# A change to a kernel

A Trainium2 kernel in Tile. Each change is traced through the code before it is run; then its result is given, and at the end why.

## The inputs

From the reference program:

~~~python
D_MODEL = 1024
BATCH = 1
SEQ = 2048
DEPTH = 1
MIX_WIDTH = D_MODEL
SB_WIDTH = D_MODEL // 2
SB_HEADS = 8
SB_HEAD_DIM = SB_WIDTH // SB_HEADS
POOL_WIDTH = MIX_WIDTH - SB_WIDTH
POOL_WINDOWS = (2, 4, 8, 16)
POOL_GROUPS = len(POOL_WINDOWS)
POOL_GROUP_DIM = POOL_WIDTH // POOL_GROUPS
IN_WIDTH = 3 * SB_WIDTH + POOL_WIDTH
D_FF = -(-8 * D_MODEL // (3 * 256)) * 256
Q_BLOCK = 128
N_MOD = 6
EPS = 1e-6
kernel_name = "hybrid_stickbreak_pool_block"
_drawn_inputs = setup_inputs
def setup_inputs(seed: int = 0) -> dict:
    key = jax.random.key(seed)
    ks = jax.random.split(key, 16)
    f32 = jnp.float32
    def nrm(k, shape, fan_in):
        return jax.random.normal(k, shape, f32) * fan_in ** -0.5
    def gain(k):
        return 1.0 + 0.05 * jax.random.normal(k, (DEPTH, D_MODEL), f32)
    return {
        "x": jax.random.normal(ks[0], (BATCH, SEQ, D_MODEL), f32),
        "c": jax.random.normal(ks[1], (BATCH, D_MODEL), f32),
        "w_cond": nrm(ks[2], (DEPTH, D_MODEL, N_MOD * D_MODEL), D_MODEL),
        "b_cond": 0.01 * jax.random.normal(ks[3], (DEPTH, N_MOD * D_MODEL), f32),
        "g_mix_pre": gain(ks[4]),
        "g_mix_post": gain(ks[5]),
        "w_in": nrm(ks[6], (DEPTH, D_MODEL, IN_WIDTH), D_MODEL),
        "w_pool": nrm(ks[7], (DEPTH, POOL_GROUPS, POOL_GROUP_DIM, POOL_GROUP_DIM), POOL_GROUP_DIM),
        "pool_scale": 1.0 + 0.1 * jax.random.normal(ks[8], (DEPTH, POOL_WIDTH), f32),
        "w_out": nrm(ks[9], (DEPTH, MIX_WIDTH, D_MODEL), MIX_WIDTH),
        "g_ffn_pre": gain(ks[10]),
        "g_ffn_post": gain(ks[11]),
        "w_gate": nrm(ks[12], (DEPTH, D_MODEL, D_FF), D_MODEL),
        "w_up": nrm(ks[13], (DEPTH, D_MODEL, D_FF), D_MODEL),
        "w_down": nrm(ks[14], (DEPTH, D_FF, D_MODEL), D_FF),
    }
def setup_inputs(seed=0):
    import zlib
    import numpy as np
    out = dict(_drawn_inputs(seed))
    spreads = {}
    factors = {'b_cond': 3.724}
    for name, (base, spread) in spreads.items():
        noise = np.random.default_rng([zlib.crc32(name.encode()), seed]).standard_normal(out[name].shape)
        drawn = base * np.exp(spread * noise) if base else spread * noise
        out[name] = __import__('jax').numpy.asarray(drawn.astype(out[name].dtype))
    for name, factor in factors.items():
        out[name] = (out[name] * factor).astype(out[name].dtype)
    return out
~~~

## The kernel

This version passes the check below. Parts that the changes do not touch are left out, as marked.

~~~python
import itertools
from contextlib import ExitStack
import concourse.bass as bass
import concourse.tile as tile
from concourse import mybir
from concourse.masks import make_identity
from concourse._compat import with_exitstack
F32 = mybir.dt.float32
F32R = mybir.dt.float32r
AF = mybir.ActivationFunctionType
ALU = mybir.AluOpType
ET = mybir.EngineType
PSUM = bass.MemoryType.PSUM
DRAM = bass.MemoryType.DRAM
P = 128
S = 2048
D = 1024
KC = D // P
HEADS = 8
DH = 64
SBW = 512
NG = 4
DFF = 2816
NF = DFF // P
TB = 512
NTB = S // TB
NT = S // P
EPS = 1e-6
NEG = -1e30
LAG = 2
OFF = 7
ZB, WB = 3, 2
FT = {"sr": 4, "p1": 1, "u2": 2, "u3": 2, "u4": 1, "cu": 2, "s": 6, "gs": 3, "tr": 4, "gf": 1}
PAIRS, HELD = 6, 4
RB = PAIRS - 1
@with_exitstack
def block_kernel(ctx, tc, x, c, w_cond, b_cond, g_mix_pre, g_mix_post, w_in, w_pool,
# ... lines 38 to 40 left out
    of = out[0]
    w_cond, w_in, w_out = w_cond[0], w_in[0], w_out[0]
    w_gate, w_up, w_down = w_gate[0], w_up[0], w_down[0]
    w_pool = w_pool[0]
    def raw(ap):
        return ap.bitcast(F32)
    def split(hi, lo, src, low=nc.vector):
        nc.scalar.copy(hi, src)
        low.tensor_tensor(lo, src, raw(hi), ALU.subtract)
    def rows(w):
        return w.rearrange("(kc p) n -> p kc n", p=P)
    def mm3(ps, terms, first=True, last=True):
        n = len(terms)
        for i, ((lh, ll), (rh, rl)) in enumerate(terms):
            nc.tensor.matmul(ps, lh, rh, start=first and i == 0, stop=False)
            nc.tensor.matmul(ps, lh, rl, start=False, stop=False)
            nc.tensor.matmul(ps, ll, rh, start=False, stop=last and i == n - 1)
    def open_pool(stack, name, bufs=1, side=None):
        kw = {"side": side} if side else {}
        return stack.enter_context(tc.tile_pool(name=name, bufs=bufs, reuse_waits="tile", **kw))
    dram = ctx.enter_context(tc.tile_pool(name="dram", bufs=1, space=DRAM))
    const = ctx.enter_context(tc.tile_pool(name="const", bufs=1))
    def dt(name, shape):
        return dram.tile(shape, F32, tag=name, name=name)
# ... lines 65 to 77 left out
    ident = const.tile([P, P], F32, tag="ident", name="ident")
    make_identity(nc, ident)
    mhalf = const.tile([P, 1], F32, tag="mhalf", name="mhalf")
    nc.vector.memset(mhalf, -0.5)
    mods = {n: const.tile([P, KC], F32, tag=n, name=n) for n in ("am", "bm", "af", "bf")}
    fx = None
    def ft(tag, name, shape=(P, TB)):
        return fx.tile(list(shape), F32, tag=tag, bufs=FT[tag], name=name)
    def rstd_of(pool, ss, name):
        v = pool.tile([P, 1], F32, tag="rs_v", bufs=2, name=f"{name}_v")
        nc.vector.tensor_scalar(v, ss, 1.0 / D, EPS, ALU.mult, ALU.add)
        r = pool.tile([P, 1], F32, tag="rs_r", bufs=2, name=f"{name}_r")
        nc.gpsimd.tensor_tensor(r, v, mhalf, ALU.pow)
        return r
    def modulated_t(pool, new_ps, xs, a, b, name):
        for half in range(2):
# ... lines 94 to 97 left out
            h32 = ft("tr", f"{name}_h{half}", (P, 4, P)) if pool is fx else pool.tile([P, 4, P], F32, tag="h32", bufs=4, name=f"{name}_h{half}")
# ... lines 99 to 110 left out
    psp = ctx.enter_context(tc.tile_pool(name="ps1", bufs=2, space=PSUM, reuse_waits="tile"))
# ... lines 112 to 114 left out
    def psum(tag, bufs, name):
        return psp.tile([P, TB], F32, tag=tag, bufs=bufs, name=name)
    turn = [0]
    def mm_ps(name, alone=False):
        turn[0] += 1
        return z_ps(name) if turn[0] % 2 and not alone else psum("mm", 1, name)
# ... lines 121 to 123 left out
    ident_r = c1.tile([P, P], F32R, tag="ident_r", name="ident_r")
    nc.vector.tensor_copy(ident_r, ident)
    ones = c1.tile([P, P], F32, tag="ones", name="ones")
    nc.vector.memset(ones, 1.0)
    one = ones[:, 0:1]
    ones_r = c1.tile([P, P], F32R, tag="ones_r", name="ones_r")
    nc.vector.tensor_copy(ones_r, ones)
    neg32 = c1.tile([P, P], F32, tag="neg32", name="neg32")
# ... lines 132 to 134 left out
    neg_r = c1.tile([P, P], F32R, tag="neg_r", name="neg_r")
    nc.vector.tensor_copy(neg_r, neg32)
    rcnt = c1.tile([P, 16], F32, tag="rcnt", name="rcnt")
    for j in range(16):
        nc.gpsimd.memset(rcnt[:, j:j + 1], 1.0 / (j + 1))
    colv = c1.tile([P, 68], F32, tag="colv", name="colv")
    cs = c1.tile([P, KC], F32, tag="cs", name="cs")
    halo = [c1.tile([P, 16], F32, tag=f"halo{g}", name=f"halo{g}") for g in range(NG)]
# ... lines 143 to 153 left out
    c_sb = cond.tile([P, KC], F32, tag="c", bufs=1, name="c_sb")
    nc.sync.dma_start(c_sb, c[0].rearrange("(p kc) -> p kc", p=P))
    vrows = cond.tile([P, P], F32, tag="vrows", bufs=1, name="vrows")
# ... lines 157 to 166 left out
    def cond_load(part, kc, wc):
        nc.sync.dma_start(wc, wc_rows[:, kc, part * D:(part + 1) * D])
        return wc
    def cond_step(acc, kc, wc, share=True):
        if kc == 0:
            nc.vector.tensor_scalar_mul(acc, wc, cs[:, 0:1])
        elif share and kc % 2:
            nc.scalar.mul(wc, wc, cs[:, kc:kc + 1])
            nc.gpsimd.tensor_tensor(acc, acc, wc, ALU.add)
        else:
            nc.vector.scalar_tensor_tensor(acc, wc, cs[:, kc:kc + 1], acc, ALU.mult, ALU.add)
    def new_wc(name):
        return cond.tile([P, D], F32, tag="wc", bufs=4, name=name)
    def new_acc(part):
        return cond.tile([P, D], F32, tag="acc", bufs=2, name=f"acc{part}")
    def column_part(acc, part, dst):
        ps = t_ps(f"cp{part}")
        for kc in range(KC):
            nc.tensor.matmul(ps[:, kc:kc + 1], acc[:, kc * P:(kc + 1) * P], ones[:, 0:1],
                             start=True, stop=True)
        nc.vector.tensor_tensor(dst, ps[:, 0:KC], colv[:, part * KC:(part + 1) * KC], ALU.add)
    def plus_one_times(dst, g0):
        nc.vector.scalar_tensor_tensor(dst, dst, 1.0, colv[:, g0:g0 + KC], ALU.add, ALU.mult)
    def gate_part(acc, part, g_post, dst):
        g = new_wc(f"g{part}")
        nc.sync.dma_start(g, g_post.partition_broadcast(P))
        hi, lo = (tokp.tile([P, D], F32R, tag=tag, name=f"gs{part}{tag}") for tag in ("xt", "xs"))
# ... lines 194 to 197 left out
        for half in range(2):
# ... lines 199 to 204 left out
    def cond_sums(part, acc):
        if part in (2, 5):
            b = cond.tile([1, D], F32, tag="brow", bufs=1, name=f"br{part}")
            nc.sync.dma_start(b, b_cond[0:1, part * D:(part + 1) * D])
        for kc in range(KC):
            cond_step(acc, kc, cond_load(part, kc, new_wc(f"wc{part}_{kc}")))
            if kc == 0 and part in (2, 5):
                nc.vector.tensor_tensor(acc[0:1, :], acc[0:1, :], b, ALU.add)
            yield
    def cond_end(part, acc):
        yield
        yield
        if part in (2, 5):
            yield from gate_part(acc, part, *((g_mix_post, gmd) if part == 2 else (g_ffn_post, gfd)))
        else:
            column_part(acc, part, mods["bf" if part == 3 else "af"])
            if part == 4:
                plus_one_times(mods["af"], 56)
    def rest_of_cond():
        end = iter(())
        for part in (2, 3, 4, 5):
            acc = new_acc(part)
            for _ in cond_sums(part, acc):
                next(end, None)
                yield
            end = cond_end(part, acc)
        for _ in end:
            yield
    def normed_rows(tb, j, xs=None):
        t0 = tb * TB + j * P
        xt = tokp.tile([P, D], F32, tag="xt", name=f"xt{tb}_{j}")
        ss = tokp.tile([P, 1], F32, tag="ss", name=f"ss{tb}_{j}")
        if xs is None:
            xs = tokp.tile([P, D], F32, tag="xs", name=f"xs{tb}_{j}")
# ... lines 239 to 246 left out
    def new_tokens(tb):
        pool = {0: ha, 1: hc, 2: hb, 3: ha}[tb]
        ht[tb] = (pool.tile([P, KC, TB], F32R, tag="hi", name=f"hth{tb}"),
                  pool.tile([P, KC, TB], F32R, tag="lo", name=f"htl{tb}"))
    def put_tokens(tb, j, xs):
        hi, lo = ht[tb]
        cols = slice(j * P, (j + 1) * P)
        for kcs, h32 in modulated_t(tokp, t_ps, xs, mods["am"], mods["bm"], f"x{tb}_{j}"):
            eng = nc.gpsimd if kcs.start == 0 else nc.vector
            def low(h=hi[:, kcs, cols], l=lo[:, kcs, cols], src=h32, eng=eng):
                nc.scalar.copy(h, src)
                eng.tensor_tensor(l, src, raw(h), ALU.subtract)
# ... lines 259 to 264 left out
    def token_ops(tb):
        new_tokens(tb)
        xs = normed_rows(tb, 0)
        yield
        for j in range(4):
            nxt = normed_rows(tb, j + 1) if j < 3 else None
            yield from put_tokens(tb, j, xs)
            xs = nxt
    def store_qk(tb, ps, dst, name):
        eh = wst.tile([P, TB], F32R, tag="eh", bufs=1, name=f"{name}_{tb}h")
        el = wst.tile([P, TB], F32R, tag="el", bufs=1, name=f"{name}_{tb}l")
        split(eh, el, ps)
        nc.sync.dma_start(dst[tb][0], raw(eh))
        nc.sync.dma_start(dst[tb][1], raw(el))
    def pool_ops(tb, ps, g):
        win = 2 << g
        u = up.tile([P, 16 + TB], F32, tag="u", name=f"u{g}_{tb}")
        def take():
            nc.scalar.copy(u[:, 16:], ps)
            nc.gpsimd.tensor_copy(u[:, 0:16], halo[g])
            nc.gpsimd.tensor_copy(halo[g], u[:, TB:TB + 16])
        yield take
        prev, step, ahead, n = u, 1, 1, 0
        while step < win:
            cur = up.tile([P, 16 + TB], F32, tag=f"us{n % 2}", name=f"us{g}_{tb}_{step}")
            yield lambda: (nc.gpsimd if attending else nc.vector).tensor_tensor(cur[:, ahead:], prev[:, ahead:],
                                                  prev[:, ahead - step:16 + TB - step], ALU.add)
            prev, step, ahead, n = cur, 2 * step, ahead + 2 * step, n + 1
        m = up.tile([P, TB], F32, tag="um", name=f"um{g}_{tb}")
        def mean():
            nc.vector.scalar_tensor_tensor(m, prev[:, 16:], 1.0 / win, u[:, 16:], ALU.mult, ALU.subtract)
            if tb == 0:
                first = up.tile([P, 16], F32, tag="uf", name=f"uf{g}")
                nc.vector.tensor_tensor(first[:, 0:win], prev[:, 16:16 + win], rcnt[:, 0:win], ALU.mult)
                nc.vector.tensor_tensor(m[:, 0:win], first[:, 0:win], u[:, 16:16 + win], ALU.subtract)
            nc.sync.dma_start(mtd[tb][4 + g], m)
# ... lines 301 to 303 left out
    def run_small():
        if urgent:
            urgent.pop(0)()
        elif small:
            op = next(small[0], None)
            if op is None:
                small.pop(0)
                run_small()
            else:
                op()
    base = {"q": 0, "k": SBW, "u": 3 * SBW}
    def chunk_load(chunk, th):
        kind, m = chunk
        nm = f"w{kind}{m}_{th}"
        w32 = wst.tile([P, KC, P], F32, tag="w32", name=f"{nm}_32")
        n0 = base[kind] + m * P
        nc.sync.dma_start(w32, rows(w_in)[:, :, n0:n0 + P])
        return (w32, wsp.tile([P, KC, P], F32R, tag="wh", name=f"{nm}_h"),
                wsp.tile([P, KC, P], F32R, tag="wl", name=f"{nm}_l"))
    def chunk_split(c, part):
        ks = slice(2 * part, 2 * part + 2)
        split(c[1][:, ks, :], c[2][:, ks, :], c[0][:, ks, :], nc.gpsimd)
    def pieces(th, chunks, tasks, loaded):
        loaded = dict(enumerate(loaded))
        for i, (n, tb) in enumerate(tasks):
            kind, m = chunks[n]
            hi, lo = ht[tb]
            nxt = tasks[i + 1][0] if i + 1 < len(tasks) else n
            if nxt != n and nxt not in loaded:
                loaded[nxt] = chunk_load(chunks[nxt], th)
                coming = loaded[nxt]
            else:
                coming = None
            w = loaded[n]
            ps = mm_ps(f"{kind}{m}_{tb}", attending)
            for k in range(KC):
                mm3(ps, [((w[1][:, k, :], w[2][:, k, :]), (hi[:, k, :], lo[:, k, :]))],
                    first=k == 0, last=k == KC - 1)
                if coming and k % 2 == 0:
                    chunk_split(coming, k // 2)
                if k == KC - 1:
                    if kind == "u":
                        ops = pool_ops(tb, ps, m)
                        urgent.append(next(ops))
                        small.append(ops)
                    else:
                        urgent.append(lambda a=(tb, ps, (qd if kind == "q" else kd)[m], f"{kind}{m}"): store_qk(*a))
                run_small()
                yield
            if th == 1:
                yield
    def v_pieces(wvs, pool):
        for tb in range(NTB):
            hi, lo = ht[tb]
            for j in range(4):
                ps = mm_ps(f"v{tb}_{j}")
                cols = slice(j * P, (j + 1) * P)
                for k in range(KC):
                    mm3(ps, [((hi[:, k, cols], lo[:, k, cols]), (wvs[0][:, k, :], wvs[1][:, k, :]))],
# ... lines 363 to 367 left out
    def store_v(tb, j, ps, pool):
        ve = pool.tile([P, HEADS, 2, DH], F32R, tag="ve", bufs=1, name=f"ve{tb}_{j}")
        split(ve[:, :, 0, :], ve[:, :, 1, :], ps.rearrange("p (h d) -> p h d", d=DH))
        nc.sync.dma_start(vd[tb][j * P:(j + 1) * P], raw(ve.rearrange("p h l d -> p h (l d)")))
    def drain_small():
        while small or urgent:
            run_small()
    def weave(main, sides):
        for n, _ in enumerate(main):
            for ops, first, every in sides:
                if n >= first and (n - first) % every == 0:
                    next(ops, None)
        for ops, _, _ in sides:
            for _ in ops:
                pass
    chunks = [("u", g) for g in range(NG)] + [(kind, hp) for hp in range(4) for kind in "qk"]
    early = [hb.tile([P, 4, D], F32, tag=tag, name=f"early_{tag}") for tag in ("hi", "lo")]
    for g in range(NG):
        nc.gpsimd.memset(halo[g], 0.0)
    new_tokens(0)
    turned = hc.tile([P, KC, TB], F32, tag="hi", name="turned")
    wcs = hc.tile([P, 4, D], F32, tag="lo", name="wcs")
    loaded = []
    def row_load(tb, j):
        t0 = tb * TB + j * P
        nc.sync.dma_start(early[tb][:, j, :], xf[t0:t0 + P, :])
        return early[tb][:, j, :]
    ready = [row_load(0, j) for j in range(4)]
    for j in range(4):
# ... lines 397 to 399 left out
    def turn_rows(j):
        for half in range(2):
            pt = t_ps(f"x0_{j}_pt{half}")
            for k in range(4):
                nc.tensor.transpose(pt[:, k * P:(k + 1) * P], ready[j][:, (4 * half + k) * P:(4 * half + k + 1) * P], ident)
            dst = turned[:, 4 * half:4 * half + 4, j * P:(j + 1) * P]
            src = pt.rearrange("p (k t) -> p k t", t=P)
            if half:
                nc.scalar.copy(dst, src)
            else:
                nc.vector.tensor_copy(dst, src)
    for kc in range(KC):
        if kc < 4:
# ... lines 413 to 415 left out
        for half in range(2):
# ... lines 417 to 424 left out
    row = cond.tile([1, D], F32, tag="brow", bufs=1, name="am_row")
    nc.scalar.copy(row[:, 0:TB], sums[0][0:1, :])
    nc.scalar.copy(row[:, TB:D], sums[1][0:1, :])
    ps = t_ps("am_columns")
    for kc in range(KC):
        nc.tensor.matmul(ps[:, kc:kc + 1], row[0:1, kc * P:(kc + 1) * P], ones[0:1, 0:1], start=True, stop=True)
    nc.vector.tensor_tensor(mods["am"], ps[:, 0:KC], colv[:, KC:2 * KC], ALU.add)
    plus_one_times(mods["am"], 48)
    column_part(acc0, 0, mods["bm"])
    def modulate(tb, kc, src):
        hi, lo = ht[tb]
        a, b = mods["am"][:, kc:kc + 1], mods["bm"][:, kc:kc + 1]
        h32 = tokp.tile([P, TB], F32, tag="h32", bufs=4, name=f"h{tb}_{kc}")
        nc.scalar.activation(hi[:, kc, :], src, AF.Identity, bias=b, scale=a)
        nc.vector.tensor_scalar(h32, src, a, b, ALU.mult, ALU.add)
        (nc.gpsimd, nc.vector)[kc % 2].tensor_tensor(lo[:, kc, :], h32, raw(hi[:, kc, :]), ALU.subtract)
    for kc in range(KC):
        modulate(0, kc, turned[:, kc, :])
# ... lines 443 to 459 left out
    def v_weight_ops():
        condst.close()
        pool = open_pool(pro, "wv", bufs=2, side="right")
        wvs.extend((pool, pool.tile([P, KC, SBW], F32R, tag="wvh", bufs=1, name="wvh"),
                    pool.tile([P, KC, SBW], F32R, tag="wvl", bufs=1, name="wvl")))
        for j in range(4):
            cols = slice(j * P, (j + 1) * P)
            w32 = pool.tile([P, KC, P], F32, tag="wv32", bufs=1, name=f"wv32_{j}")
            nc.sync.dma_start(w32, rows(w_in)[:, :, 2 * SBW + j * P:2 * SBW + (j + 1) * P])
            yield
            for part in range(4):
                ks = slice(2 * part, 2 * part + 2)
                split(wvs[1][:, ks, cols], wvs[2][:, ks, cols], w32[:, ks, :])
                yield
    weave(pieces(0, chunks, tasks, loaded),
          [(token1_ops(), 0, 1), (split1, 1, 1), (rest_of_cond(), 26, 3), (token_ops(2), 100, 6), (v_weight_ops(), 152, 2)])
    drain_small()
    def pool_map_ops():
        pool = wvs[0]
        p32 = pool.tile([P, KC, P], F32, tag="wv32", bufs=1, name="wp32")
        nc.sync.dma_start(p32[:, 0:NG], w_pool.rearrange("g p n -> p g n"))
        yield
        for g in range(NG):
            wp.append([pool.tile([P, P], F32R, tag=f"wp{n}{g}", bufs=1, name=f"wp{n}{g}") for n in "hl"])
# ... lines 484 to 489 left out
    def out_weight_ops():
        w32 = hc.tile([P, KC, TB], F32, tag="hi", name="wo32")
        parts = hc.tile([P, 2, 4, TB], F32R, tag="lo", name="wo_parts")
        jobs = [(k, half) for k in (4, 5, 6, 7, 0, 1, 2, 3) for half in range(2)]
        def load(i):
            k, half = jobs[i]
            nc.sync.dma_start(w32[:, i % KC], w_out[k * P:(k + 1) * P, half * TB:(half + 1) * TB])
        def store(i):
            k, half = jobs[i]
            for l in range(2):
                nc.sync.dma_start(wod[k][l][:, half * TB:(half + 1) * TB], raw(parts[:, l, i % 4]))
        for i in range(4):
            load(i)
        yield
        pss = {}
        for i in range(len(jobs) + 1):
            if i < len(jobs):
                split(parts[:, 0, i % 4], parts[:, 1, i % 4], w32[:, i % KC], (nc.gpsimd, nc.vector)[i % 2])
                if jobs[i][0] < 4:
                    store(i)
            if i + 4 < len(jobs):
                load(i + 4)
            yield
            if i in pss:
                split(parts[:, 0, (i - 1) % 4], parts[:, 1, (i - 1) % 4], pss[i])
                store(i - 1)
                yield
            if i < len(jobs) and jobs[i][0] >= 4:
                pss[i + 1] = t_ps(f"wf{i}")
                mm3(pss[i + 1], [(wp[jobs[i][0] - 4], (parts[:, 0, i % 4], parts[:, 1, i % 4]))])
# ... lines 520 to 522 left out
    def first_filler_ops():
        for part in range(4):
            chunk_split(first_filler, part)
            yield
# ... lines 527 to 532 left out
    def block_loads(h, tb):
        hp, j = h // 2, h % 2
        r = slice(j * DH, (j + 1) * DH)
        kt = qkp.tile([P, TB], F32R, tag="kt", bufs=6, name=f"kt{h}_{tb}")
        vt = att.tile([P, 4, P], F32R, tag="vt", bufs=6, name=f"vt{h}_{tb}")
        kv[h, tb] = kt, vt
        qt = qkp.tile([P, 2, TB], F32R, tag="qt", name=f"qt{h}_{tb}")
        for l in range(2):
            half = slice(l * DH, (l + 1) * DH)
            nc.sync.dma_start(raw(qt[half]), qd[hp][tb][:, r, :].rearrange("l d t -> d l t"))
            nc.sync.dma_start(raw(kt[half]), kd[hp][tb][l, r, :])
        nc.sync.dma_start(raw(vt), vd[tb][:, h, :].rearrange("(b p) e -> p b e", p=P))
        return qt
    qts, prevs, avs, wss = {}, {}, {}, {}
    scans, last_store = [], []
    def weights_step(u, i):
# ... lines 549 to 551 left out
        L = (i + 1) * P if diag else TB
# ... lines 553 to 559 left out
        sg = att.tile([P, TB], F32, tag="sg", bufs=5, name=f"sg{nm}")
# ... lines 561 to 563 left out
    def scan_step(u, i, z, sg, L, nm):
        diag = u[1] == u[2]
        pr = att.tile([P, TB + 1], F32, tag="pr", bufs=6, name=f"pr{nm}")
# ... lines 567 to 570 left out
        nc.vector.tensor_tensor_scan(pr[:, 0:L][:, ::-1], z[:, 0:L][:, ::-1], sg[:, 0:L],
                                     one if diag else prevs[i][:, 0:1], ALU.mult, ALU.bypass)
        w = att.tile([P, TB], F32, tag="w", bufs=OFF + 4, name=f"w{nm}")
        nc.gpsimd.tensor_tensor(w[:, 0:L], sg[:, 0:L], pr[:, 1:L + 1], ALU.mult)
        prevs[i] = pr
        wss.setdefault(u, []).append(w)
    def turn_step(u, b):
        h, tb, sc = u
        i0 = b if sc == tb else 0
        lo0 = i0 * P
        nm = f"{h}_{tb}_{sc}_{b}"
        wt = t_ps(f"wt{nm}")
        for i in range(i0, 4):
            nc.tensor.transpose(wt[:, i * P:(i + 1) * P], wss[u][i][:, b * P:(b + 1) * P], ident)
        wh = att.tile([P, TB], F32R, tag="wth", bufs=4, name=f"wth{nm}")
        wl = att.tile([P, TB], F32R, tag="wtl", bufs=4, name=f"wtl{nm}")
        split(wh[:, lo0:], wl[:, lo0:], wt[:, lo0:])
        return wh, wl, lo0
    def values_step(u, b, wh, wl, lo0):
        h, tb, sc = u
        hp, j = h // 2, h % 2
        first = sc == tb and b == 0
        last = sc == 0 and b == 3
        if first:
            avs[h, tb] = av_ps(f"av{h}_{tb}")
# ... lines 596 to 599 left out
        if last:
            o1 = wsp.tile([DH, TB], F32, tag="o1", bufs=1, name=f"o1_{h}_{tb}")
            nc.scalar.copy(o1, av[DH:P, :])
            nc.vector.tensor_tensor(o1, av[0:DH, :], o1, ALU.add)
            store = lambda: nc.sync.dma_start(mtd[tb][hp, j * DH:(j + 1) * DH, :], o1)
            if (h, tb) == (HEADS - 1, NTB - 1):
# ... lines 606 to 608 left out
    def unit_loads(u):
        h, tb, sc = u
        if sc == tb:
            qts[h, tb] = block_loads(h, tb)
# ... lines 613 to 616 left out
    def fillers():
        yield from pieces(1, chunks, tasks, [first_filler])
        while small or urgent:
            run_small()
            yield
# ... lines 622 to 624 left out
    N_PIECES = 9 * 2 * len(chunks) + 10
# ... lines 626 to 628 left out
    HB_FREE = N_PIECES - 10 - 18 + 1
    END = 78
    START = 34
# ... lines 632 to 636 left out
    def wo_load():
        nonlocal wo_next
        for l in range(2):
            nc.sync.dma_start(raw(wo[wo_next][l]), wod[wo_next][l])
        wo_next += 1
    SEQUENCE = [sb * NT // 2 + half * 4 + i for sb in range(2) for i in range(4) for half in range(2)]
# ... lines 643 to 645 left out
    def mix_load(T):
        tb, cols = T // 4, slice((T % 4) * P, (T % 4 + 1) * P)
        m32 = (wst if T in SEQUENCE[:2] else op0).tile([P, KC, P], F32, tag="w32", name=f"m32_{T}")
        nc.sync.dma_start(m32, mtd[tb][:, :, cols].rearrange("k p t -> p k t"))
        return T, m32
    def mix_split(T, m32):
        mh = wsp.tile([P, KC, P], F32R, tag="wh", name=f"mh_{T}")
        ml = wsp.tile([P, KC, P], F32R, tag="wl", name=f"ml_{T}")
        for half in range(2):
            ks = slice(4 * half, 4 * half + 4)
            split(mh[:, ks], ml[:, ks], m32[:, ks])
        return T, mh, ml
    def mix_products(T, mh, ml):
        pss = []
        for nh in range(2):
            cs2 = slice(nh * TB, (nh + 1) * TB)
            pss.append(f_ps(f"mix{T}_{nh}"))
            for k in range(KC):
                mm3(pss[nh], [((mh[:, k, :], ml[:, k, :]), (wo[k][0][:, cs2], wo[k][1][:, cs2]))],
                    first=k == 0, last=k == KC - 1)
                yield
        mixed[T] = pss
    FIRST_LOADS = (len(steps) - 14, len(steps) - 10)
    FIRST_SPLITS = (len(steps) - 3, len(steps) + 2)
    PER_STEP = 3
    firsts, products = [], []
    def mix_pieces(count):
        while products and count:
            if next(products[0], 0) == 0:
                products.pop(0)
            else:
                count -= 1
    waiting = []
    spent = 0.0
    for n in range(len(steps) + OFF):
        if n < len(steps):
# ... lines 682 to 685 left out
            spent += 2.5 if u[1] == u[2] else 4.0
        if len(scans) > 1 or n >= len(steps) and scans:
            scan_step(*scans.pop(0))
        if len(waiting) > LAG:
# ... lines 690 to 693 left out
        goal = START + (N_PIECES - START) * spent / (4 * sum(area[:END]))
        while fill is not None and taken < goal:
            taken += 1
            if next(fill, 0) == 0:
                fill = None
        for pool, here in ((hb, not wo and taken >= HB_FREE), (ha, len(wo) == 4 and fill is None)):
            if here:
                hi, lo = (pool.tile([P, 4, D], F32R, tag=tag, name=f"wo_{pool.name}{tag}")
# ... lines 702 to 717 left out
    ring = open_pool(ctx, "ring", bufs=RB)
    SBT = S // 2
    NTS = SBT // P
    HK = KC // 2
    HF = NF // 2
    used = [0]
    def operand(name):
        used[0] += 1
        pool = fx if fx is not None and used[0] % (RB + 1) == 0 else ring
        return [pool.tile([P, TB], F32R, tag=f"w{n}", bufs=1 if pool is fx else RB, name=f"{name}_{n}") for n in "hl"]
    def new_ops(pool, sb, names):
        return {n: (pool.tile([P, HK, TB], F32R, tag=f"{n}h", bufs=1, name=f"{n}h{sb}"),
                    pool.tile([P, HK, TB], F32R, tag=f"{n}l", bufs=1, name=f"{n}l{sb}")) for n in names}
    EARLY = ("b11", "b21", "t2", "t3")
    LATE = ("t1", "t4", "b22")
    def put(ops, n, cols, src, low=nc.vector):
        split(ops[n][0][:, :, cols], ops[n][1][:, :, cols], src, low)
    h2st = ExitStack()
    ops = new_ops(open_pool(h2st, "ops0"), 0, EARLY)
    op2st = ExitStack()
    op0 = open_pool(op2st, "op0")
    op = open_pool(op2st, "op2", bufs=2)
    gm = op.tile([P, D], F32, tag="gm", bufs=1, name="gm")
    nc.sync.dma_start(gm, gmd)
    def after_mix(T):
        pss = mixed.pop(T)
        xt = op.tile([P, D], F32, tag="xt", name=f"xr{T}")
        nc.sync.dma_start(xt, xf[T * P:(T + 1) * P, :])
        ss = op.tile([P, 2], F32, tag="ss", name=f"mss{T}")
        x1 = op.tile([P, D], F32, tag="x1", name=f"x1_{T}")
        halves = [slice(nh * TB, (nh + 1) * TB) for nh in range(2)]
        for nh in range(2):
            nc.scalar.activation(x1[:, halves[nh]], pss[nh], AF.Square, accum_out=ss[:, nh:nh + 1])
        nc.vector.tensor_tensor(ss[:, 0:1], ss[:, 0:1], ss[:, 1:2], ALU.add)
        r = rstd_of(op, ss[:, 0:1], f"mr{T}")
        for nh in range(2):
            nc.vector.scalar_tensor_tensor(x1[:, halves[nh]], pss[nh], r, gm[:, halves[nh]], ALU.mult, ALU.mult)
            nc.gpsimd.tensor_tensor(x1[:, halves[nh]], x1[:, halves[nh]], xt[:, halves[nh]], ALU.add)
        nc.sync.dma_start(x1d[T], x1)
        s2 = op.tile([P, 1], F32, tag="s2", name=f"s2_{T}")
        nc.scalar.activation(xt, x1, AF.Square, accum_out=s2)
        r2 = rstd_of(op, s2, f"fr{T}")
        xs = ft("gf", f"x1s{T}", (P, D)) if T == SEQUENCE[-1] else xt
        nc.vector.tensor_scalar_mul(xs, x1, r2)
        return xs
    held_rows = {}
    def put_h2(T, xs, pool=None):
        i, second = T % NTS % HK, T % NTS >= HK
        cols = slice(i * P, (i + 1) * P)
        for kcs, h32 in modulated_t(pool or op, f_ps, xs, mods["af"], mods["bf"], f"f{T}"):
            nc.sync.dma_start(h2d[T][:, kcs, :], h32)
            if T >= NTS:
                continue
            low_k = kcs.start == 0
            if not second:
                n = "b11" if low_k else "b21"
                put(ops, n, cols, h32)
                held_rows[n] = h32
            elif low_k:
                held_rows["b12"] = h32
            else:
                t3, t2 = held_rows["b12"], held_rows["b11"]
                nc.vector.tensor_tensor(t3, h32, t3, ALU.subtract)
                put(ops, "t3", cols, t3)
                nc.vector.tensor_tensor(t2, t3, t2, ALU.add)
                put(ops, "t2", cols, t2)
                for n, t in (("t1", h32), ("t4", held_rows["b21"])):
                    nc.gpsimd.tensor_tensor(t, t, t2, ALU.subtract)
                    nc.sync.dma_start(lated[n][i], t)
    steps = []
    class Step:
        def __init__(self, pairs, split, mm, take=()):
            self.pairs, self.split, self.mm, self.take, self.ahead = pairs, split, mm, list(take), []
    def quarters(w32):
        return [w32[:, i, k:k + HK, :].rearrange("p k n -> p (k n)") for i in (0, 1) for k in (0, HK)]
    def matrix(kind, src, sb, j, take):
        name = f"{kind}{sb}_{j}"
        st = {}
        def load():
            pool = ring if kind == "g" else fx
            st["w32"] = w32 = pool.tile([P, 2, KC, P], F32, tag="w32", bufs=1, name=f"{name}_32")
            for i, f in enumerate((j, j + HF)):
                nc.sync.dma_start(w32[:, i], rows(src)[:, :, f * P:(f + 1) * P])
            st["a11"], st["a12"], st["s1"], st["a22"] = quarters(w32)
        def s3():
            st["s3"] = ft("sr", f"{name}_s3")
            nc.gpsimd.tensor_tensor(st["s3"], st["a11"], st["s1"], ALU.subtract)
        def s1():
            nc.gpsimd.tensor_tensor(st["s1"], st["s1"], st["a22"], ALU.add)
        def s2():
            st["s2"] = ft("sr", f"{name}_s2")
            nc.gpsimd.tensor_tensor(st["s2"], st["s1"], st["a11"], ALU.subtract)
        def s4():
            st["s4"] = ft("sr", f"{name}_s4")
            nc.gpsimd.tensor_tensor(st["s4"], st["a12"], st["s2"], ALU.subtract)
        turn_back = sb == 1 and j == 0
        def plus(tag, ps, rest):
            t = ft("tr" if turn_back else tag, f"{tag}{name}")
            nc.vector.tensor_tensor(t, ps, rest, ALU.add)
            return t
        def take_p1(ps):
            st["p1"] = ft("tr" if turn_back else "cu" if sb == j == 0 and kind == "u" else "p1", f"p1{name}")
            nc.scalar.copy(st["p1"], ps)
        def take_p6(ps):
            st["u2"] = plus("u2", ps, st["p1"])
        def take_p7(ps):
            st["u3"] = plus("u3", ps, st["u2"])
        def take_p5(ps):
            take(1, 1, ps, st["u3"])
            st["u4"] = plus("u4", ps, st["u2"])
        def step(w, t, after):
            def split_w():
                h, l = operand(f"{name}_{w}")
                split(h, l, st[w])
                st[w + "r"] = [x.rearrange("p (k n) -> p k n", k=HK) for x in (h, l)]
            def mm():
                st["ps"] = ps = f_ps(f"{t}_{name}")
                (wh, wl), (th, tl) = st[w + "r"], ops[t]
                mm3(ps, [((wh[:, k, :], wl[:, k, :]), (th[:, k, :], tl[:, k, :])) for k in range(HK)])
                return ps
            s = Step(1, split_w, mm)
            s.take = [(1, lambda: after(s.ps))]
            return s
        r = [step("a11", "b11", take_p1),
             step("a12", "b21", lambda ps: take(0, 0, ps, st["p1"])),
             step("s2", "t2", take_p6),
             step("s3", "t3", take_p7),
             step("s1", "t1", take_p5),
             step("a22", "t4", lambda ps: take(1, 0, ps, st["u3"])),
             step("s4", "b22", lambda ps: take(0, 1, ps, st["u4"]))]
        r[0].ahead = [(8, load), (5, s3), (5, s1), (4, s2), (-4 if sb == j == 0 else 1, s4)]
        return r
    def gate_up(sb, j):
        ss = {}
        def take_gate(i, tb, ps, rest):
            s = ss[i, tb] = ft("s", f"s{sb}_{j}_{i}{tb}")
            nc.vector.tensor_tensor(s, ps, rest, ALU.add)
            nc.scalar.activation(s, s, AF.Silu)
        def keep(n, s):
            nc.sync.dma_start(ga[sb][n][:, j, :], s)
        def take_up(i, tb, ps, rest):
            s = ss[i, tb]
            u = ft("cu", f"cu{sb}_{j}_{i}{tb}")
            nc.vector.tensor_tensor(u, ps, rest, ALU.add)
            nc.gpsimd.tensor_tensor(s, s, u, ALU.mult)
            if (i, tb) != (0, 1):
                keep({(0, 0): "a11", (1, 1): "a22", (1, 0): "a12"}[i, tb], s)
                return
            a11, a12, a22 = ss[0, 0], ss[1, 0], ss[1, 1]
            s3, s2, s4 = (ft("gs", f"g{n}{sb}_{j}") for n in ("s3", "s2", "s4"))
            nc.gpsimd.tensor_tensor(s3, a11, s, ALU.subtract)
            keep("s3", s3)
            nc.gpsimd.tensor_tensor(s, s, a22, ALU.add)
            keep("s1", s)
            nc.gpsimd.tensor_tensor(s2, s, a11, ALU.subtract)
            keep("s2", s2)
            nc.gpsimd.tensor_tensor(s4, a12, s2, ALU.subtract)
            keep("s4", s4)
        g, u = matrix("g", w_gate, sb, j, take_gate), matrix("u", w_up, sb, j, take_up)
        r = g[:2] + u[:2] + g[2:4] + u[2:4] + g[4:] + u[4:] if sb == j == 0 else g + u
        if sb == 0 and j > 0:
            for i, at in [(j - 1, {HF - 2: 7, HF - 1: 1}.get(j, 10))] + [(j, 9)] * (j == HF - 1):
                for n, op in zip((8, 5, 4, 2, 0), down_sums(i)):
                    r[at].ahead.append((n, op))
        return r
    def combine(eng, b11, b12, b21, b22):
        for n, t, x, y, op in (("t3", b12, b22, b12, ALU.subtract), ("t2", b11, b12, b11, ALU.add),
                               ("t1", b22, b22, b11, ALU.subtract), ("t4", b21, b21, b11, ALU.subtract)):
            eng.tensor_tensor(t, x, y, op)
            yield n, t
    def down_sums(j):
        st = []
        def load():
            for i, n0 in ((j, 0), (j, TB), (j + HF, 0), (j + HF, TB)):
                st.append(ft("tr", f"wd{i}_{n0}"))
                nc.sync.dma_start(st[-1], w_down[i * P:(i + 1) * P, n0:n0 + TB])
            st.append(combine(nc.gpsimd, *st))
        def one():
            n, t = next(st[4])
            nc.sync.dma_start(td[n][:, j, :], t)
        return [load] + [one] * 4
    def raw_tokens(tags, sb, i):
        r = []
        for n, tag in enumerate(tags):
            t = ft(tag, f"hs{sb}_{i}_{n}", (P, HK, P))
            half, k = n % 2, n // 2 * HK
            nc.sync.dma_start(t, h2d[sb * NTS + half * HK + i][:, k:k + HK, :])
            r.append(t)
        return r
    def late_operands():
        slots = ["tr"] * 4 + ["gs"] * 3 + ["u4"]
        todo = [(n, i) for n in LATE for i in range(HK)]
        raw = []
        def load():
            if len(raw) < len(todo):
                n, i = todo[len(raw)]
                t = ft(slots[len(raw) % len(slots)], f"{n}{i}_raw", (P, HK, P))
                nc.sync.dma_start(t, lated[n][i] if n in lated else h2d[HK + i][:, HK:KC, :])
                raw.append(t)
        for _ in slots:
            load()
        for m, (n, i) in enumerate(todo):
            put(ops, n, slice(i * P, (i + 1) * P), raw[m], (nc.vector, nc.gpsimd)[m % 2])
            load()
            if m % 2:
                yield
        yield
        put_h2(*late.pop(0), fx)
        yield
    def token_operands():
        raw = raw_tokens(["sr"] * 4, 1, 0)
        yield
        for i in range(HK):
            cols = slice(i * P, (i + 1) * P)
            b11, b12, b21, b22 = raw
            for n, t in (("b11", b11), ("b21", b21), ("b22", b22)):
                put(ops, n, cols, t)
                yield
            for n, t in combine(nc.gpsimd, *raw):
                yield
                put(ops, n, cols, t)
            if i + 1 < HK:
                raw = raw_tokens(["sr"] * 4, 1, i + 1)
                yield
    def down(sb, dn):
        st = {}
        slots = ["s"] * 4 + ["u2", "u2", "u3", "u3"]
        wd_rows = w_down.rearrange("(i j p) n -> i p j n", p=P, i=2)
        quads = []
        def start():
            st["gf"] = gf = ft("gf", f"gf{sb}", (P, D))
            nc.sync.dma_start(gf, gfd)
            st["ss"] = dn().tile([P, NTS, 2], F32, tag="fss", bufs=1, name=f"fss{sb}")
            for n in ("v", "u"):
                st[n] = [ft(slots.pop(0), f"y{sb}_{n}{i}") for i in range(HK)]
        def add_block(ps, i, j, g, w):
            cols = slice(i * P, (i + 1) * P)
            mm3(ps, [((g[0][:, cols], g[1][:, cols]), w)], first=j == 0, last=j == HF - 1)
        def phase(n, a, b, parts, held=0):
            if b[0] == "b":
                src = wd_rows[b[1] == "2"][:, :, (b[2] == "2") * TB:][:, :, 0:TB]
            else:
                src = td[b]
            ph = {}
            QF = 3 if n == "p1" else 4
            def chunk(j):
                name = f"{sb}{n}_{j}"
                def load_g():
                    m = min(QF, HF - j)
                    t = (ring, fx)[len(quads) % 2].tile([P, 4, TB], F32, tag="w32", bufs=1, name=f"g{name}")
                    quads.append(t)
                    ph["gq", j // QF] = t
                    nc.sync.dma_start(t[:, 0:m], ga[sb][a][:, j:j + m, :])
                def load_w():
                    ph["w", j] = t = ft("tr", f"w{name}")
                    nc.sync.dma_start(t, src[:, j, :])
                def split_gw():
                    pairs = []
                    for kind, s in (("g", ph["gq", j // QF][:, j % QF, :]), ("w", ph["w", j])):
                        if j >= HF - held:
                            pair = [dn().tile([P, TB], F32R, tag=f"{kind}k{l}", bufs=held, name=f"{kind}{name}{l}") for l in "hl"]
                        else:
                            pair = operand(f"{kind}{name}")
                        split(*pair, s)
                        pairs.append(pair)
                    ph[j] = pairs
                def mm():
                    if j == 0:
                        ph["ps"] = [f_ps(f"dn{sb}{n}_{i}") for i in range(HK)]
                    for i in range(HK):
                        add_block(ph["ps"][i], i, j, *ph[j])
                s = Step(2, split_gw, mm)
                if j % QF == 0:
                    s.ahead.append((5, load_g))
                s.ahead.append((5, load_w))
                if j == HF - 1:
                    s.take = [(1 + m + 2 * i, lambda i=i, f=f: f(i, ph["ps"][i]))
                              for i in range(HK) for m, f in enumerate(parts)]
                if held and j >= HF - held:
                    s.mm = lambda: None
                    s.take = []
# ... lines 999 to 1001 left out
                def tail(i):
                    def mm():
                        for j in range(HF - held, HF):
                            add_block(ph["ps"][i], i, j, *ph[j])
                    after = [(i, f) for f in parts[:2]] + ([(i - 1, parts[3])] if i else []) + [(i, parts[2])]
                    after += [(i, parts[3])] * (i == HK - 1)
                    return Step(0, lambda: None, mm, [(1, lambda i=i, f=f: f(i, ph["ps"][i])) for i, f in after])
                r += [tail(i) for i in range(HK)]
            return r
        def add(t, ps, rest):
            nc.vector.tensor_tensor(t, ps, rest, ALU.add)
        def half_done(t, row, half, junk, eng=nc.gpsimd):
            nc.scalar.activation(junk, t, AF.Square, accum_out=st["ss"][:, row, half:half + 1])
            eng.tensor_tensor(t, t, st["gf"][:, half * TB:(half + 1) * TB], ALU.mult)
        def row_tile(tag, kind, row):
            if not sb:
                return ft(tag, f"{kind}{sb}_{row}{tag}")
            return dn().tile([P, TB], F32, tag=f"{kind}{tag}", bufs=NTS, name=f"{kind}{sb}_{row}{tag}")
        def fetch(row):
            st["x1", row] = [row_tile(tag, "x1b", row) for tag in ("cu", "s")]
            for half, t in enumerate(st["x1", row]):
                nc.sync.dma_start(t, x1d[sb * NTS + row][:, half * TB:(half + 1) * TB])
            if not sb:
                st["c", row] = c = ft("gs", f"cr{row}")
                nc.sync.dma_start(c, f0d[row])
        def norm(row):
            r = st["ss"][:, row, 0:1]
            nc.vector.tensor_tensor(r, r, st["ss"][:, row, 1:2], ALU.add)
            nc.vector.tensor_scalar(r, r, 1.0 / D, EPS, ALU.mult, ALU.add)
            nc.gpsimd.tensor_tensor(r, r, mhalf, ALU.pow)
        def finish(row, c):
            r = st["ss"][:, row, 0:1]
            T = sb * NTS + row
            x1 = st["x1", row]
            for half in (1, 0):
                nc.vector.scalar_tensor_tensor(c[half], c[half], r, x1[half], ALU.mult, ALU.add)
                nc.sync.dma_start(of[T * P:(T + 1) * P, half * TB:(half + 1) * TB], c[half])
        def first_half(row, ps, rest):
            c = st["c", row] = row_tile("gs", "c", row)
            add(c, ps, rest)
        def first_half_done(row, ps):
            c = st["c", row]
            half_done(c, row, int(row >= HK), ps)
            if not sb:
                nc.sync.dma_start(f0d[row], c)
        def p1(i, ps):
            nc.scalar.copy(st["u"][i], ps)
            if sb:
                fetch(HK + i)
        def p2(i, ps):
            first_half(i, ps, st["u"][i])
            if sb:
                fetch(i)
        def p6(i, ps):
            add(st["u"][i], ps, st["u"][i])
        def p7(i, ps):
            add(st["v"][i], ps, st["u"][i])
        def p5(i, ps):
            first_half(HK + i, ps, st["v"][i])
        def p5_done(i, ps):
            first_half_done(HK + i, ps)
            if not sb and i == HK - 1:
                fetch(HK)
                fetch(HK + 1)
        def p4(i, ps):
            add(st["v"][i], ps, st["v"][i])
        def p4_end(i, ps):
            finish(HK + i, (st["v"][i], st["c", HK + i]))
            if not sb:
                fetch((HK + i + 2) % NTS)
        def p3_done(i, ps):
            half_done(st["u"][i], i, 1, ps, nc.vector if sb and i == HK - 1 else nc.gpsimd)
        def p3_end(i, ps):
            finish(i, (st["c", i], st["u"][i]))
            if not sb and i + 2 < HK:
                fetch(i + 2)
        r = []
        for n, a, b, parts in (
                ("p1", "a11", "b11", [p1]),
                ("p2", "a12", "b21", [p2, lambda i, ps: first_half_done(i, ps)]),
                ("p6", "s2", "t2", [p6]),
                ("p7", "s3", "t3", [p7]),
                ("p5", "s1", "t1", [p6, p5, p5_done]),
                ("p4", "a22", "t4", [p4, lambda i, ps: half_done(st["v"][i], HK + i, 0, ps), lambda i, ps: norm(HK + i), p4_end]),
                ("p3", "s4", "b22", [p6, p3_done, lambda i, ps: norm(i), p3_end])):
            r += phase(n, a, b, parts, HELD if sb and n == "p3" else 0)
        r[0].ahead.append((0, start))
        return r
    dnst = ExitStack()
    pools = {}
    def halves():
        def switch():
            nonlocal ops, h2st
            h2st.close()
            h2st = ExitStack()
            ops = new_ops(open_pool(h2st, "ops1"), 1, EARLY + LATE)
        def last():
            h2st.close()
            pools[1] = open_pool(dnst, "dn1")
        r = []
        for sb in range(2):
            for j in range(HF):
                r += gate_up(sb, j)
            d = down(sb, lambda sb=sb: pools[sb])
            d[0].ahead.insert(0, (0, last if sb else switch))
            if sb == 0:
                ops1_at = len(r) + 1
            r += d
        return r, ops1_at
    steps, ops1_at = halves()
    ahead = {}
    for n, s in enumerate(steps):
        for k, do in s.ahead:
            ahead.setdefault(max(n - k, -1), []).append(do)
    split_to = 0
    def split_up_to(n):
        nonlocal split_to
        while split_to < len(steps) and sum(s.pairs for s in steps[n:split_to + 1]) <= PAIRS:
            steps[split_to].split()
            split_to += 1
    late = []
    def produce(T):
        nonlocal fx, split_to
        if T == SEQUENCE[-1]:
            ahead[-1].pop(0)()
            while split_to < 2:
                steps[split_to].split()
# ... lines 1129 to 1147 left out
    sides = {0: late_operands, ops1_at: token_operands}
    ops.update(new_ops(open_pool(h2st, "ops0b"), 0, LATE))
    takes, side = {}, None
    for do in ahead.pop(-1):
        do()
    for n, s in enumerate(steps):
        for do in ahead.get(n, []):
            do()
        s.ps = s.mm()
# ... lines 1157 to 1159 left out
        if n in sides:
            side = sides[n]()
        if side is not None and (n < HF or n % 4) and next(side, 0) == 0:
            side = None
        for k, do in s.take:
# ... lines 1165 to 1170 left out
_INS = ["x", "c", "w_cond", "b_cond", "g_mix_pre", "g_mix_post", "w_in", "w_pool", "pool_scale",
        "w_out", "g_ffn_pre", "g_ffn_post", "w_gate", "w_up", "w_down"]
_OUT = ((1, S, D), "float32")
def kernel(**inputs):
# ... lines 1175 to 1179 left out
    for name in _INS:
        a = _np.ascontiguousarray(inputs[name])
        arrays[f"in_{name}_dram"] = a
        args.append(nc.dram_tensor(f"in_{name}_dram", a.shape, mybir.dt.from_np(a.dtype), kind="ExternalInput").ap())
    o = nc.dram_tensor("out_0_dram", _OUT[0], F32, kind="ExternalOutput").ap()
# ... lines 1185 to 1189 left out
~~~

## The check

Each version is built for the chip and then run in the instruction-level simulator with its race detector on. The run must end, and the outputs must be finite and agree with the reference within bounds. A version can fail by a data race, a semaphore race, a deadlock, NaN or inf, wrong values, a read of memory that it has not written, or a refusal by the build. The simulator fills memory that was never written with NaN and refuses most reads of bytes that still belong to an earlier tile. Tile gives a tile its slot at its first write; tiles of one tag take their slots in the order in which the code first writes them, while other ready work may be reordered; a deadlock over slots is found when the kernel is built.

## Change 1, to the kernel above

~~~diff
--- before.py
+++ after.py
@@ -845,7 +845,9 @@
              step("s1", "t1", take_p5),
              step("a22", "t4", lambda ps: take(1, 0, ps, st["u3"])),
              step("s4", "b22", lambda ps: take(0, 1, ps, st["u4"]))]
-        r[0].ahead = [(8, load), (5, s3), (5, s1), (4, s2), (-4 if sb == j == 0 else 1, s4)]
+        early = 16 if turn_back else 0
+        r[0].ahead = [(8 + early, load), (5 + early, s3), (5 + early, s1), (4 + early, s2),
+                      (-4 if sb == j == 0 else 1 + early, s4)]
         return r
     def gate_up(sb, j):
         ss = {}
@@ -917,7 +919,7 @@
         for _ in slots:
             load()
         for m, (n, i) in enumerate(todo):
-            put(ops, n, slice(i * P, (i + 1) * P), raw[m], (nc.vector, nc.gpsimd)[m % 2])
+            put(ops, n, slice(i * P, (i + 1) * P), raw[m])
             load()
             if m % 2:
                 yield
@@ -1034,7 +1036,11 @@
             T = sb * NTS + row
             x1 = st["x1", row]
             for half in (1, 0):
-                nc.vector.scalar_tensor_tensor(c[half], c[half], r, x1[half], ALU.mult, ALU.add)
+                if half or sb and row == HK - 1:
+                    nc.vector.scalar_tensor_tensor(c[half], c[half], r, x1[half], ALU.mult, ALU.add)
+                else:
+                    nc.scalar.mul(c[half], c[half], r)
+                    nc.gpsimd.tensor_tensor(c[half], c[half], x1[half], ALU.add)
                 nc.sync.dma_start(of[T * P:(T + 1) * P, half * TB:(half + 1) * TB], c[half])
         def first_half(row, ps, rest):
             c = st["c", row] = row_tile("gs", "c", row)
~~~

### Trace

1. The diff by hunk.
 - `matrix`: for `turn_back` matrices (`sb == 1 and j == 0`, kinds g and u), 16 is added to the lead of `load`, `s3`, `s1`, `s2` and `s4`. It touches tag `w32` (bufs=1) in `ring` for g and `fx` for u, and `fx` tag `sr` (bufs 4).
 - `late_operands`: the low-half subtract is always on the default `nc.vector`; it touches tiles of `ops`.
 - `finish`: for half 0, except row 3 of sb 1, one vector instruction becomes `nc.scalar.mul` in place plus a gpsimd add. It touches `c[0]`, `r` and `x1[0]`.

2. Positions. `turn_back` is assigned in `matrix` before the new line uses it. Let step 0 be the first step of `down(0)`. `phase` appends one step per chunk, `HF` = 11, over seven phases, with `held` 0 for sb 0, so there are 77 steps (lines 999 to 1001 are left out; tails are built from `held`). Then `gate_up(1, 0)` gives `r = g + u`: g occupies 77..83 and u 84..90.
 - g: `load` 77-24 = 53 (formerly 69), `s3` and `s1` 56, `s2` 57, `s4` 60.
 - u: `load` 60 (formerly 76), `s3` and `s1` 63, `s2` 64, `s4` 67.

3. Is the `w32` slot free of other users between 53 and g's last read? `load_g` writes `(ring, fx)[len(quads) % 2].tile(... tag="w32", bufs=1 ...)`, five steps ahead of each `j % QF == 0`. In p1 `QF` is 3, giving quads 0..3; the six other phases have `QF` 4 (j = 0, 4, 8), giving quads 4..21.
 - First trips: quad 0 goes to ring and quad 1 to fx.
 - p4 covers steps 55..65: quad 16 (ring) at 50, quad 17 (fx) at 54, quad 18 (ring) at 58.
 - p3 covers 66..76: quad 19 (fx) at 61, quad 20 (ring) at 65, quad 21 (fx) at 69.
 Formerly g's load at 69 followed the last ring quad (65), and u's load at 76 followed the last fx quad (69). Now g's tile comes between ring quads 16 and 18, and u's tile at 60 comes before fx quads 19 and 21.

4. When is g's `w32` released? Its quarters are `a11`, `a12`, `s1` and `a22`. Their readers include `split(h, l, st[w])` for step 82 (`a22`) and step 81 (`s1`), besides the gpsimd sums. The tile remains live until those splits have run. Quad 18 shares the tag in the same pool with one buffer and is first written later in code order, so its DMA waits for the split of step 82.

5. Could that split run before quad 18 arrives? Splits write `operand` tiles `wh` and `wl`: five slots in `ring` and one in `fx`, taken in code order. Quad 18 feeds p4's chunks j = 8, 9, 10, steps 63..65, two pairs each. The operands of step 82 come at least 22 pairs later in p3 alone, so they reuse slots only after the matmuls of 63..65 have read theirs. Those matmuls need splits that read `ph["gq", 2]`, which is quad 18. The chain closes: quad 18's DMA waits for g's release, g's release waits for the split of step 82, that split waits for operand slots, and those wait for steps 63..65, which wait for quad 18. Reordering other ready work cannot break this, because both tags keep their code order.

6. Same question for u's `fx` tile: loaded at 60, it is held until step 89's split, while quads 19 (61) and 21 (69) need that slot for steps 66..69 and 74..76. A second cycle of the same form appears.

7. Does `sr` add anything? `token_operands` starts near step 1 and has 32 yields at three per four steps, so it ends near 44, before 56. Six tiles go into four slots; u's `s2` needs g's `s3` slot, read by the split of step 80. That wait is already trapped behind step 63, so it is not the first fault.

8. `late_operands` on vector: `split` gives `low.tensor_tensor(lo, src, raw(hi), ...)`, all SBUF tiles, the same instruction that odd/even alternation already issued there for even m. Legal, with the same values.

9. `finish`: `c[0]` is `st["v"][i]` or `st["c", i]`, SBUF tiles, so gpsimd touches no PSUM. A `[P, 1]` scale on ScalarE is allowed, as the Trainium skill says of ACTIVATE's pointer operands. Product then sum is the same formula, and `x1[0]` is filled by `fetch`. No fault here.

10. Weighing: hunks two and three close. Hunk one puts a long-lived tile ahead of quads 18 and 19 in single-buffer tags, and the resulting slot cycle is certain on every schedule. The forecast is a deadlock over slots, found when the kernel is built.

Verdict before the run: it deadlocks (chance of passing: 3 in 100).

### Result

The version deadlocked.

~~~text
DeadlockException: Deadlock detected!
Tile gf1_21957 (needed by I-21958, InstDMACopy from kernel.py::951) is waiting for a slot of tag 'gf' of pool 'fx' (bufs=1); all of that tag's slots are held by gf0_16448.
Tile x1b0_6cu_18285 (needed by I-18287, InstDMACopy from kernel.py::1025) is waiting for a slot of tag 'cu' of pool 'fx' (bufs=2); all of that tag's slots are held by x1b0_4cu_18117, x1b0_5cu_18123.
Tile x1b0_6s_18286 (needed by I-18288, InstDMACopy from kernel.py::1025) is waiting for a slot of tag 's' of pool 'fx' (bufs=6); all of that tag's slots are held by x1b0_4s_18118, x1b0_5s_18124, y0_v0_16451, y0_v1_16452, y0_v2_16453, y0_v3_16454.
Tile g0p4_8_17956 (needed by I-17957, InstDMACopy from kernel.py::972) is waiting for a slot of tag 'w32' of pool 'ring' (bufs=1); all of that tag's slots are held by g1_0_32_17827.
Tile g0p3_0_18037 (needed by I-18038, InstDMACopy from kernel.py::972) is waiting for a slot of tag 'w32' of pool 'fx' (bufs=1); all of that tag's slots are held by u1_0_32_18012.
Tile w0p3_1_18065 (needed by I-18066, InstDMACopy from kernel.py::975) is waiting for a slot of tag 'tr' of pool 'fx' (bufs=4); all of that tag's slots are held by w0p3_0_18039, w0p4_10_18008, w0p4_8_17958, w0p4_9_17982.
If the tiles on a line above must be live at the same time, raise bufs= for their tag or give some of them another tag.
  line 1191, in kernel: with tile.TileContext(nc) as tc:
~~~

## Trying a fix

Steps 5 and 6 found it: in `ring`, `g0p4_8` waits for the `w32` slot held by `g1_0_32`; in `fx`, `g0p3_0` waits for `u1_0_32`. A lead of 16 extra steps sets it off. Both loads must follow their pool's last quad, at 65 and 69.

~~~diff
--- before.py
+++ after.py
@@ -846,5 +846,5 @@
              step("a22", "t4", lambda ps: take(1, 0, ps, st["u3"])),
              step("s4", "b22", lambda ps: take(0, 1, ps, st["u4"]))]
-        early = 16 if turn_back else 0
+        early = 3 if turn_back else 0
         r[0].ahead = [(8 + early, load), (5 + early, s3), (5 + early, s1), (4 + early, s2),
                       (-4 if sb == j == 0 else 1 + early, s4)]
~~~

With 3, g loads at 66, after ring's quad at 65, and u at 73, after fx's quad at 69. Each waits only for splits of steps up to 73 or 76, which read nothing from the new tiles. The four `sr` slots carry g's three sums and u's first; u's `s2` waits for the split of step 80, as before. The lead stays longer than the original. A fault hidden in the other two hunks is the remaining, small risk. Chance of passing: 90 in 100.

The patched version passed the check.

The run confirms that the slot cycle is gone with 3 extra steps; the patched version was not run on a chip. It gives up 13 of the 16 extra steps. "u's `s2` waits for the split of step 80, as before" is wrong: any freed `sr` slot serves, and g's `s2` is done after step 79's split and `s4`. The other two hunks pass alongside but were not tested alone.

## Why change 1 failed

The rule that decides the case is that tiles of one tag take their slots in code order, and that a slot is freed after its last reader. The code order comes from the stated check, and the message shows which tiles held the slots. Before the change the load lead was 8, so each load came after the last quad that `down(0)` puts in its pool, and no quad of `down(0)` waited behind it.

On a chip. The build stops while the instructions are being ordered, so no program exists and nothing reaches a chip.

The trace in hindsight. Steps 2 to 6 decided it: loads at 53 and 60 and quads at 58 and 61 recount correctly. Step 6 asserted the second cycle briefly; the message names `w32` as blocked in both pools, which agrees with it. Step 7's "ends near 44" recounts: `token_operands` has 1 + 4 × 7 + 3 = 32 yields, and the printed `(n < HF or n % 4)` advances it about three steps in four; nothing in the outcome needs it. In step 2 the 77 steps rest partly on left-out lines of `phase`.

The vector subtract of step 8 and the ScalarE and gpsimd pair of step 9 both remain in the patched version, which the check accepts. One claim in step 7 is false: u's `s2` does not need g's `s3` slot in particular, since any freed `sr` slot serves. The readers of g's `s2` are the split of step 79 and `s4`, while g's `s3` is read by the split of step 80. The verdict does not rest on it.

To carry over. When a load is moved earlier in a tag shared with other tiles, list which tiles of that tag are first written between the new place and the old one. With `bufs=1`, check whether any reader of the moved tile depends on one of them. With more slots, check whether those tiles can still get a slot while the moved tile holds its own.
